# Tidying pass over the whole streaming-step kernel: the semaphore-count helper, constants, helper signatures, parameter names and the form of wait thresholds

A Trainium2 kernel in raw Bass, reviewed for correctness before it was run.

## The reference

~~~python
import math
import jax, jax.numpy as jnp
from jax import lax
import numpy as np
D_MODEL = 2048
BATCH = 1
SEQ = 512
DEPTH = 1
DEC_BATCH = 1
DEC_SEQ = 32
PAST_LEN = 256
CHUNK = 64
EPS = 1e-6
D_CONV = D_MODEL // 2
CONV_WIDTH = 31
CONV_STATE = CONV_WIDTH - 1
N_HEADS = 8
D_HEAD = 64
D_VHEAD = 2 * D_HEAD
D_ATTN = N_HEADS * D_VHEAD
ROPE_THETA = 10000.0
Q_BLOCK = 128
NEG_INF = -1e30
PEER_HEADS = 8
PEER_NKEYS = 128
PEER_EXPERTS = PEER_NKEYS * PEER_NKEYS
PEER_DKEY = 128
PEER_TOPK = 16
PEER_BLOCK = 128
OFF_GLU_A = 0
OFF_GLU_B = OFF_GLU_A + D_CONV
OFF_Q = OFF_GLU_B + D_CONV
OFF_K = OFF_Q + N_HEADS * 2 * D_HEAD
OFF_V = OFF_K + N_HEADS * 2 * D_HEAD
OFF_GATE_C = OFF_V + D_ATTN
OFF_GATE_A = OFF_GATE_C + D_MODEL
D_IN_PROJ = OFF_GATE_A + D_MODEL
kernel_name = "hybrid_conformer_diffattn_peer_stream_step"
def lambda_init(layer):
    return 0.8 - 0.6 * math.exp(-0.3 * layer)
def rms_norm(x, g):
    xf = x.astype(jnp.float32)
    y = xf * lax.rsqrt(jnp.mean(xf * xf, axis=-1, keepdims=True) + EPS)
    return (y * g.astype(jnp.float32)).astype(x.dtype)
def layer_norm(x, g, b):
    xf = x.astype(jnp.float32)
    mu = jnp.mean(xf, axis=-1, keepdims=True)
    var = jnp.mean(jnp.square(xf - mu), axis=-1, keepdims=True)
    y = (xf - mu) * lax.rsqrt(var + EPS)
    return (y * g.astype(jnp.float32) + b.astype(jnp.float32)).astype(x.dtype)
def rope(x, pos):
    half = D_HEAD // 2
    inv = ROPE_THETA ** (-jnp.arange(half, dtype=jnp.float32) / half)
    ang = pos.astype(jnp.float32)[:, None] * inv[None, :]
    cos = jnp.cos(ang)[:, None, None, :]
    sin = jnp.sin(ang)[:, None, None, :]
    xf = x.astype(jnp.float32)
    x1, x2 = xf[..., :half], xf[..., half:]
    return jnp.concatenate([x1 * cos - x2 * sin, x2 * cos + x1 * sin], axis=-1).astype(x.dtype)
def diff_core(q, k, v, mask, lam):
    s = jnp.einsum('bqhcd,bkhcd->bhcqk', q, k).astype(jnp.float32) * (D_HEAD ** -0.5)
    if mask is not None:
        s = jnp.where(mask[None, None, None], s, NEG_INF)
    p = jax.nn.softmax(s, axis=-1)
    a = p[:, :, 0] - lam * p[:, :, 1]
    return jnp.einsum('bhqk,bkhe->bqhe', a.astype(v.dtype), v)
def attn_branch(z, pos, k_past, v_past, p, lam_init):
    B_, T_, _ = z.shape
    q = z[..., OFF_Q:OFF_K].reshape(B_, T_, N_HEADS, 2, D_HEAD)
    k = z[..., OFF_K:OFF_V].reshape(B_, T_, N_HEADS, 2, D_HEAD)
    v = z[..., OFF_V:OFF_GATE_C].reshape(B_, T_, N_HEADS, D_VHEAD)
    q = rope(rms_norm(q, p['q_norm_g']), pos)
    k = rope(rms_norm(k, p['k_norm_g']), pos)
    f32 = jnp.float32
    lam = (jnp.exp(jnp.sum(p['lambda_q1'].astype(f32) * p['lambda_k1'].astype(f32)))
           - jnp.exp(jnp.sum(p['lambda_q2'].astype(f32) * p['lambda_k2'].astype(f32)))
           + lam_init)
    if k_past is None:
        nb = T_ // Q_BLOCK
        qb = jnp.moveaxis(q.reshape(B_, nb, Q_BLOCK, N_HEADS, 2, D_HEAD), 1, 0)
        k_chunk = jnp.arange(T_) // CHUNK
        def blk(args):
            qi, i = args
            q_chunk = (i * Q_BLOCK + jnp.arange(Q_BLOCK)) // CHUNK
            mask = k_chunk[None, :] <= q_chunk[:, None]
            return diff_core(qi, k, v, mask, lam)
        o = lax.map(blk, (qb, jnp.arange(nb)))
        o = jnp.moveaxis(o, 0, 1).reshape(B_, T_, N_HEADS, D_VHEAD)
    else:
        k_all = jnp.concatenate([k_past, k], axis=1)
        v_all = jnp.concatenate([v_past, v], axis=1)
        o = diff_core(q, k_all, v_all, None, lam)
    o = rms_norm(o, p['subln_g']) * (1.0 - lam_init)
    return o.reshape(B_, T_, D_ATTN), k, v
def conv_branch(z, conv_hist, p):
    glu = z[..., OFF_GLU_A:OFF_GLU_B] * jax.nn.sigmoid(z[..., OFF_GLU_B:OFF_Q])
    u = jnp.concatenate([conv_hist.astype(glu.dtype), glu], axis=1)
    w = p['conv_dw_w'].reshape(CONV_WIDTH, 1, D_CONV).astype(u.dtype)
    c = lax.conv_general_dilated(u, w, window_strides=(1,), padding='VALID',
                                 dimension_numbers=('NWC', 'WIO', 'NWC'),
                                 feature_group_count=D_CONV)
    c = c + p['conv_dw_b']
    c = layer_norm(c, p['conv_ln_g'], p['conv_ln_b'])
    c = c * jax.nn.sigmoid(c)
    return c @ p['w_conv_out'], u[:, -CONV_STATE:]
def peer(h, w_pq, sub_k1, sub_k2, u_tab, v_tab):
    B_, T_, D = h.shape
    flat = h.reshape(-1, D)
    n = flat.shape[0]
    nblk = -(-n // PEER_BLOCK)
    flat = jnp.pad(flat, ((0, nblk * PEER_BLOCK - n), (0, 0)))
    f32 = jnp.float32
    half = PEER_DKEY // 2
    def blk(xb):
        q = (xb @ w_pq).reshape(PEER_BLOCK, PEER_HEADS, PEER_DKEY).astype(f32)
        s1 = jnp.einsum('thd,nd->thn', q[..., :half], sub_k1.astype(f32))
        s2 = jnp.einsum('thd,nd->thn', q[..., half:], sub_k2.astype(f32))
        v1, i1 = lax.top_k(s1, PEER_TOPK)
        v2, i2 = lax.top_k(s2, PEER_TOPK)
        cand = (v1[..., :, None] + v2[..., None, :]).reshape(PEER_BLOCK, PEER_HEADS, PEER_TOPK * PEER_TOPK)
        cidx = (i1[..., :, None] * PEER_NKEYS + i2[..., None, :]).reshape(PEER_BLOCK, PEER_HEADS, PEER_TOPK * PEER_TOPK)
        sc, j = lax.top_k(cand, PEER_TOPK)
        idx = jnp.take_along_axis(cidx, j, axis=-1)
        g = jax.nn.softmax(sc, axis=-1)
        ue = u_tab[idx]
        ve = v_tab[idx]
        a = jnp.einsum('td,thkd->thk', xb, ue).astype(f32)
        wgt = (g * jax.nn.gelu(a, approximate=False)).astype(xb.dtype)
        return jnp.einsum('thk,thkd->td', wgt, ve)
    out = lax.map(blk, flat.reshape(nblk, PEER_BLOCK, D))
    return out.reshape(-1, D)[:n].reshape(B_, T_, D)
def layer(x, pos, conv_hist, k_past, v_past, p, lam_init):
    h = rms_norm(x, p['norm1_g'])
    z = h @ p['w_in']
    conv_out, conv_state = conv_branch(z, conv_hist, p)
    attn_o, k_new, v_new = attn_branch(z, pos, k_past, v_past, p, lam_init)
    attn_out = attn_o @ p['w_attn_out']
    merged = (jax.nn.sigmoid(z[..., OFF_GATE_C:OFF_GATE_A]) * conv_out
              + jax.nn.sigmoid(z[..., OFF_GATE_A:D_IN_PROJ]) * attn_out)
    x = x + merged @ p['w_out']
    h2 = rms_norm(x, p['norm2_g'])
    x = x + peer(h2, p['peer_wq'], p['peer_k1'], p['peer_k2'], p['peer_u'], p['peer_v'])
    return x, k_new, v_new, conv_state
def setup_inputs(seed: int = 0) -> dict:
    key = jax.random.key(seed)
    ks = jax.random.split(key, 32)
    nrm = jax.random.normal
    f = jnp.float32
    L = DEPTH
    return {
        'x_prompt': nrm(ks[0], (BATCH, SEQ, D_MODEL), f),
        'x_sample': nrm(ks[1], (DEC_BATCH, DEC_SEQ, D_MODEL), f),
        'cache_attn_k': nrm(ks[2], (L, DEC_BATCH, PAST_LEN, N_HEADS, 2, D_HEAD), f),
        'cache_attn_v': nrm(ks[3], (L, DEC_BATCH, PAST_LEN, N_HEADS, D_VHEAD), f),
        'state_conv': nrm(ks[4], (L, DEC_BATCH, CONV_STATE, D_CONV), f) * 0.5,
        'norm1_g': 1.0 + 0.02 * nrm(ks[5], (L, D_MODEL), f),
        'w_in': nrm(ks[6], (L, D_MODEL, D_IN_PROJ), f) * D_MODEL ** -0.5,
        'conv_dw_w': nrm(ks[7], (L, CONV_WIDTH, D_CONV), f) * CONV_WIDTH ** -0.5,
        'conv_dw_b': 0.02 * nrm(ks[8], (L, D_CONV), f),
        'conv_ln_g': 1.0 + 0.02 * nrm(ks[9], (L, D_CONV), f),
        'conv_ln_b': 0.02 * nrm(ks[10], (L, D_CONV), f),
        'w_conv_out': nrm(ks[11], (L, D_CONV, D_MODEL), f) * D_CONV ** -0.5,
        'q_norm_g': 1.0 + 0.02 * nrm(ks[12], (L, D_HEAD), f),
        'k_norm_g': 1.0 + 0.02 * nrm(ks[13], (L, D_HEAD), f),
        'lambda_q1': 0.1 * nrm(ks[14], (L, D_HEAD), f),
        'lambda_k1': 0.1 * nrm(ks[15], (L, D_HEAD), f),
        'lambda_q2': 0.1 * nrm(ks[16], (L, D_HEAD), f),
        'lambda_k2': 0.1 * nrm(ks[17], (L, D_HEAD), f),
        'subln_g': 1.0 + 0.02 * nrm(ks[18], (L, D_VHEAD), f),
        'w_attn_out': nrm(ks[19], (L, D_ATTN, D_MODEL), f) * D_ATTN ** -0.5,
        'w_out': nrm(ks[20], (L, D_MODEL, D_MODEL), f) * D_MODEL ** -0.5,
        'norm2_g': 1.0 + 0.02 * nrm(ks[21], (L, D_MODEL), f),
        'peer_wq': nrm(ks[22], (L, D_MODEL, PEER_HEADS * PEER_DKEY), f) * D_MODEL ** -0.5,
        'peer_k1': nrm(ks[23], (L, PEER_NKEYS, PEER_DKEY // 2), f) * (PEER_DKEY // 2) ** -0.5,
        'peer_k2': nrm(ks[24], (L, PEER_NKEYS, PEER_DKEY // 2), f) * (PEER_DKEY // 2) ** -0.5,
        'peer_u': nrm(ks[25], (L, PEER_EXPERTS, D_MODEL), f) * D_MODEL ** -0.5,
        'peer_v': nrm(ks[26], (L, PEER_EXPERTS, D_MODEL), f) * 0.5,
    }
def reference(x_prompt, x_sample, cache_attn_k, cache_attn_v, state_conv,
              norm1_g, w_in, conv_dw_w, conv_dw_b, conv_ln_g, conv_ln_b, w_conv_out,
              q_norm_g, k_norm_g, lambda_q1, lambda_k1, lambda_q2, lambda_k2, subln_g,
              w_attn_out, w_out, norm2_g, peer_wq, peer_k1, peer_k2, peer_u, peer_v):
    pos_p = jnp.arange(x_prompt.shape[1])
    pos_s = x_sample.shape[1] * 0 + PAST_LEN + jnp.arange(x_sample.shape[1])
    xp, xs = x_prompt, x_sample
    kp_l, vp_l, cp_l, ksl, vsl, csl = [], [], [], [], [], []
    for l in range(DEPTH):
        p = dict(norm1_g=norm1_g[l], w_in=w_in[l], conv_dw_w=conv_dw_w[l], conv_dw_b=conv_dw_b[l],
                 conv_ln_g=conv_ln_g[l], conv_ln_b=conv_ln_b[l], w_conv_out=w_conv_out[l],
                 q_norm_g=q_norm_g[l], k_norm_g=k_norm_g[l], lambda_q1=lambda_q1[l],
                 lambda_k1=lambda_k1[l], lambda_q2=lambda_q2[l], lambda_k2=lambda_k2[l],
                 subln_g=subln_g[l], w_attn_out=w_attn_out[l], w_out=w_out[l], norm2_g=norm2_g[l],
                 peer_wq=peer_wq[l], peer_k1=peer_k1[l], peer_k2=peer_k2[l],
                 peer_u=peer_u[l], peer_v=peer_v[l])
        li = lambda_init(l)
        zero_hist = jnp.zeros((xp.shape[0], CONV_STATE, D_CONV), xp.dtype)
        xp, kp, vp, cp = layer(xp, pos_p, zero_hist, None, None, p, li)
        xs, ks_, vs_, cs_ = layer(xs, pos_s, state_conv[l], cache_attn_k[l], cache_attn_v[l], p, li)
        kp_l.append(kp); vp_l.append(vp); cp_l.append(cp)
        ksl.append(ks_); vsl.append(vs_); csl.append(cs_)
    k_prompt = jnp.stack(kp_l); v_prompt = jnp.stack(vp_l); conv_prompt = jnp.stack(cp_l)
    k_sample = jnp.stack(ksl); v_sample = jnp.stack(vsl); conv_sample = jnp.stack(csl)
    return (xp, xs, k_prompt, v_prompt, conv_prompt, k_sample, v_sample, conv_sample)
_drawn_inputs = setup_inputs
def setup_inputs(seed=0):
    import zlib
    import numpy as np
    out = dict(_drawn_inputs(seed))
    spreads = {}
    factors = {'conv_ln_g': 7.93,
     'conv_ln_b': 8.538,
     'lambda_q1': 3.953,
     'subln_g': 2.691,
     'q_norm_g': 2.923,
     'k_norm_g': 2.78,
     'norm2_g': 2.754}
    for name, (base, spread) in spreads.items():
        noise = np.random.default_rng([zlib.crc32(name.encode()), seed]).standard_normal(out[name].shape)
        drawn = base * np.exp(spread * noise) if base else spread * noise
        out[name] = __import__('jax').numpy.asarray(drawn.astype(out[name].dtype))
    for name, factor in factors.items():
        out[name] = (out[name] * factor).astype(out[name].dtype)
    return out
~~~

## The kernel before

This version passed the check below.

Parts that the change does not touch are left out, as marked.

~~~python
import numpy as np
import concourse.bass as bass
from concourse import mybir
from concourse.alu_op_type import AluOpType as ALU
from contextlib import ExitStack
F32 = mybir.dt.float32
F32R = mybir.dt.float32r
U32 = mybir.dt.uint32
ACT = mybir.ActivationFunctionType
AX = mybir.AxisListType
P = 128
TP, TS = 512, 32
T = TP + TS
HT = T // 2
PAST = 256
DM = 2048
NH = 8
DH = 64
KD = DM // P
KC = 8
TAPS = 31
HIST = TAPS - 1
CHUNK = 64
EPS = 1e-6
LAM0 = 0.8 - 0.6
TOPK = 16
NKEY = 128
UNITW = 2048
NZ, NA, NC_, NO, NQ, NU, NV = 72, 8, 8, 16, 8, 128, 128
U_ATT = NZ
U_OUT = NZ + NA + NC_
U_PQ = U_OUT + NO
U_PU = U_PQ + NQ
U_PV = U_PU + NU
UNITS = U_PV + NV
ZPH = 9
QT = TP // P
STEPS = QT + 1
GRP = 8
NGRP = NKEY // GRP
GB = 16
NGB = T // GB
TOPK_UNITS = 8
TT = 5
LN_PIECE = 4
C_COS, C_SIN, C_ID, C_BLK, C_PERM, C_ONES, C_NEG, C_END = np.cumsum([0, TP, TP, P, P, P, P, 64]).tolist()
L_IOTA, L_IOTA16, L_BLK16, L_END = np.cumsum([0, P, 16, P]).tolist()
(P_G1, P_G2, P_CW, P_CB, P_LG, P_LB, P_QG, P_KG, P_SUB, P_END) = np.cumsum(
    [0, KD, KD, NH * TAPS, NH, NH, NH, 1, 1, 1]).tolist()
S_EPS, S_NLAM, S_SUB, S_MX, S_NM, S_SUM, S_RC, S_C1, S_L, S_END = 0, 1, 2, 4, 6, 8, 10, 12, 14, 18
class Count:
    def __init__(self, sem):
        self.sem, self.base, self.n, self.trip = sem, 0, 0, None
    def by(self, ins, k=1):
        self.n += k
        return ins.then_inc(self.sem, k)
    def value(self):
        return self.base + self.n
    def loop(self, i, per):
        self.outer = self.base + self.n
        self.base, self.n, self.trip = i * per + self.outer, 0, per
    def endloop(self, rounds):
        assert self.n == self.trip, (self.n, self.trip)
        self.base, self.n = self.outer + rounds * self.trip, 0
def build(nc, w_all, x_t, consts, late, params, lams, keys_t, past_k, past_v, hist,
          y_t, k_t, v_n, cst_p, cst_s):
    ctx = ExitStack()
    with ctx:
        base = (nc.sbuf_base + 31) // 32 * 32
        top = nc.sbuf_usable_end
        class Area:
            def __init__(self, at, size):
                self.at, self.end = at, at + size
            def take(self, name, shape, dt=F32):
                n = int(np.prod(shape[1:])) * 4
                assert self.at + n <= self.end, (name, self.at + n - self.end)
                t = nc.alloc_sbuf_tensor_at(name, shape, dt, offset=self.at)
                self.at += (n + 31) // 32 * 32
                return t
        BIG = 2 * KD * T * 4
        HALF = BIG // 2
        X0, Y0 = base, base + BIG
        W0 = Y0 + BIG
        M0 = W0 + 6 * UNITW * 4
# ... lines 85 to 92 left out
        MT = misc.at
        MEND = top
# ... lines 95 to 156 left out
        GO = ag.at
# ... lines 158 to 180 left out
        pair = [ctx.enter_context(nc.psum_tensor(f"pair{i}", [P, 2, 512], F32)) for i in range(2)]
        S = ctx.enter_context(nc.psum_tensor("S", [P, 2, 512], F32))
        TO = ctx.enter_context(nc.psum_tensor("TO", [P, 2, 512], F32))
        PV = [p[:, :, 0:HT] for p in pair]
        SV, TOV = S[:, :, 0:HT], TO[:, :, 0:HT]
        def two(ap):
            return ap.rearrange("p (a b) -> p a b", a=2)
        gate_scr = nc.dram_tensor("gate_scr", (2 * KD, P, T), F32, kind="Internal").ap()
        x2_scr = nc.dram_tensor("x2_scr", (KD, P, T), F32, kind="Internal").ap()
        a_scr = nc.dram_tensor("a_scr", (NKEY, P, T), F32, kind="Internal").ap()
        g_scr = nc.dram_tensor("g_scr", (NGB, P, NKEY, GB), F32, kind="Internal").ap()
        def sem(name):
            return ctx.enter_context(nc.semaphore(name))
# ... lines 194 to 203 left out
        sq_ready, stat_ready, std_ready = sem("sq_ready"), sem("stat_ready"), sem("std_ready")
        rot_ready, rot_taken, norm_done = sem("rot_ready"), sem("rot_taken"), sem("norm_done")
        vt_ready, v_ready = sem("vt_ready"), sem("v_ready")
        k_stored, v_stored, gate_stored = sem("k_stored"), sem("v_stored"), [sem("gate_stored0"), sem("gate_stored1")]
        past_loaded, hist_loaded, glu_ready, conv_done, cstate_stored = (
            sem("past_loaded"), sem("hist_loaded"), sem("glu_ready"), sem("conv_done"), sem("cstate_stored"))
        sc_ready, nmax_ready, exp_done, a_ready = sem("sc_ready"), sem("nmax_ready"), sem("exp_done"), sem("a_ready")
        tr_ready, at_ready, av_ready, o_ready = sem("tr_ready"), sem("at_ready"), sem("av_ready"), sem("o_ready")
        mean_ready, csq_ready, var_ready, lnstd_ready = (
            sem("mean_ready"), sem("csq_ready"), sem("var_ready"), sem("lnstd_ready"))
# ... lines 214 to 227 left out
        acc_loaded = [sem(f"acc_loaded{i}") for i in range(4)]
        al_loaded, gl_loaded, w_prepped = sem("al_loaded"), sem("gl_loaded"), sem("w_prepped")
        acc_added, y_stored = sem("acc_added"), sem("y_stored")
        block = ctx.enter_context(nc.Block())
        @block.sync
        def _(sp):
            def load_w(pairno, slot):
                sp.dma_start(raw[:, slot, :], w_all[bass.ds(pairno * 2 + slot, 1)].rearrange("a p n -> p (a n)"))\
                    .then_inc(w_loaded[slot], 16)
            for s in (av_ready, conv_done, cstate_stored, norm_done, v_stored, tr_ready, exp_done, k_stored, sc_ready,
                      o_ready, at_ready, *gate_stored, *a_stored, *g_stored, *x2_stored):
                sp.sem_inc(s, 1)
            for i in range(4):
                sp.dma_start(xs[:, 4 * i:4 * i + 4, :], x_t[:, 4 * i:4 * i + 4, :]).then_inc(x_loaded[i], 16)
                if i == 1:
                    load_w(0, 0)
            load_w(0, 1)
            def z_loads(hp, last):
                for r in range(2):
                    h = hp * 2 + r
                    for i in range(ZPH):
                        n = r * ZPH + i
                        sp.wait_ge(lo_ready, hp * (2 * ZPH) + (n + 1))
                        load_w(hp * ZPH + (n // 2 + 1), n % 2)
                        if i == 1:
                            sp.wait_ge(av_ready, h * STEPS + 1)
                            sp.dma_start(pk[:, :], past_k[bass.ds(h, 1)].rearrange("a p n -> p (a n)"))\
                                .then_inc(past_loaded, 16)
                            sp.wait_ge(cstate_stored, h * 32 + 1)
                            sp.dma_start(pv[:, :, :], past_v[bass.ds(h, 1)].rearrange("a p b n -> p (a b) n"))\
                                .then_inc(past_loaded, 16)
                        if i == 2:
                            sp.wait_ge(conv_done, h + 1)
                            sp.dma_start(u[:, HIST + TP:HIST + TP + HIST],
                                         hist[bass.ds(h, 1)].rearrange("a p n -> p (a n)")).then_inc(hist_loaded, 16)
                        if i == 5:
                            sp.wait_ge(norm_done, h * 3 + 2 + 1)
                            sp.dma_start(k_t[bass.ds(h, 1)].rearrange("a p n -> p (a n)"), kn_t[:, :])\
                                .then_inc(k_stored, 16)
                            sp.wait_ge(v_ready, h + 1)
                            sp.dma_start(v_n[0:TP, bass.ds(h, 1), :].rearrange("(b p) a n -> p b (a n)", p=P), v_tok[:, :, :])\
                                .then_inc(v_stored, 16)
                            sp.dma_start(v_n[TP:T, bass.ds(h, 1), :].rearrange("p a n -> p (a n)"), v_smp[0:TS, :])\
                                .then_inc(v_stored, 16)
                        if i == 7:
                            sp.wait_ge(glu_ready, h + 1)
                            sp.dma_start(cst_p[bass.ds(h, 1)].rearrange("a p n -> p (a n)"), u[:, TP:TP + HIST])\
                                .then_inc(cstate_stored, 16)
                            o = HIST + TP + TS
                            sp.dma_start(cst_s[bass.ds(h, 1)].rearrange("a p n -> p (a n)"), u[:, o:o + HIST])\
                                .then_inc(cstate_stored, 16)
            with sp.Fori(0, NH // 2) as hp:
                z_loads(hp, False)
            sp.wait_ge(gate_stored[0], 16 * 2 * NH + 1)
            sp.wait_ge(gate_stored[1], 16 * 2 * NH + 1)
            sp.wait_ge(av_ready, NH * STEPS + 1)
            sp.wait_ge(conv_done, NH + 1)
            sp.wait_ge(cstate_stored, 32 * NH + 1)
            sp.wait_ge(v_stored, 32 * NH + 1)
            def merge_loads(v, gate0, tile0):
                for n in range(2):
                    sp.wait_ge(lo_ready, v * 2 + (n + 1 + NZ + tile0 // 2))
                    load_w(v + ((NZ + tile0 // 2) // 2 + 1), n)
                    for k in range(2):
                        ct = v * 4 + (2 * n + k)
# ... lines 293 to 330 left out
            for s in x2_stored:
                sp.wait_ge(s, 16 * KD // 2 + 1)
            sp.wait_ge(w_prepped, GRP)
            for s in a_stored:
                sp.wait_ge(s, 16 * GRP + 1)
# ... lines 336 to 345 left out
            for s in a_stored:
                sp.wait_ge(s, 16 * NU // 2 + 1)
            sp.wait_ge(w_prepped, 2 * GRP)
            load_ag(2)
            with sp.Fori(1, NGRP - 2) as g:
                for n in range(GRP):
                    sp.wait_ge(lo_ready, g * GRP + (n + 1 + U_PV))
                    load_w(g * (GRP // 2) + (U_PV // 2 + 1 + n // 2), n % 2)
                sp.wait_ge(w_prepped, g * GRP + 2 * GRP)
                load_ag(g + 2)
            for n in range(2 * GRP - 2):
# ... lines 357 to 389 left out
        def _(act):
# ... lines 391 to 412 left out
            def std(inv_n):
                act.activation(rstd[:, :], SV, ACT.Sqrt, scale=inv_n, bias=sm[:, S_EPS:S_EPS + 1]).then_inc(std_ready, 1)
            def z_slot(hp, r, i):
                h = hp * 2 + r
                n = r * ZPH + i
                j = n % 2
                un = hp * (2 * ZPH) + n
                def next_hi():
                    act.wait_ge(unit_done, un + 1)
                    hi(hp * ZPH + (n // 2 + 1), j)
                if i >= 5:
                    next_hi()
                act.wait_ge(zb_full, un + 3)
                if i in (0, 1):
                    m = h * 3 + i
                    act.wait_ge(norm_done, m + 1)
                    act.wait_ge(conv_done, h + 1)
                    act.activation(sq[:, :], zb[:, j, :], ACT.Square).then_inc(sq_ready, 1)
# ... lines 431 to 445 left out
                own.by(act.activation(v_tok[:, :, :].rearrange("p b n -> p (b n)"), TO[:, 0, :], ACT.Copy))
                act.activation(v_smp[0:TS, :], TO[0:TS, 1, 0:P], ACT.Copy).then_inc(v_ready, 1)
            def att_exp(g, i):
                pr = TS if i == QT else P
                keys = PAST + TS if i == QT else (i + 1) * P
                act.wait_ge(nmax_ready, g + 1)
                act.wait_ge(tr_ready, g + 1)
                for c in range(2):
                    ins = act.activation(e[0:pr, c, 0:keys], S[0:pr, c, 0:keys], ACT.Exp, scale=DH ** -0.5,
                                         bias=sm[0:pr, S_NM + c:S_NM + c + 1], accum_out=sm[0:pr, S_SUM + c:S_SUM + c + 1])
                    (own.by(ins) if c == 0 else ins.then_inc(exp_done, 1))
            def att_at(g, i):
                act.wait_ge(tr_ready, g + 1 + 1)
                act.wait_ge(av_ready, g + 1)
                if i < QT:
                    act.activation(a_t[:, 0:(i + 1) * P], TO[:, 0, 0:(i + 1) * P], ACT.Copy).then_inc(at_ready, 1)
                else:
                    own.by(act.activation(a_t[:, 0:2 * TS], TO[:, 0, 0:2 * TS], ACT.Copy))
                    act.activation(a_t[0:TS, 2 * TS:3 * TS], TO[0:TS, 0, 2 * TS:3 * TS], ACT.Copy).then_inc(at_ready, 1)
            def att_o(h, g, i):
                w = TS if i == QT else P
                act.wait_ge(av_ready, g + 1 + 1)
                if i == 0:
                    act.wait_ge(norm_done, h * 3 + 1)
                act.activation(oraw[:, i * P:i * P + w], TO[:, 1, 0:w], ACT.Copy).then_inc(o_ready, 1)
                if i == QT:
                    act.wait_ge(o_ready, g + 1 + 1)
                    act.wait_ge(norm_done, h * 3 + 2 + 1)
                    act.activation(sq[:, :], oraw[:, :], ACT.Square).then_inc(sq_ready, 1)
            per = 2 * (1 + STEPS + 1)
            with act.Fori(0, NH // 2) as hp:
                own.loop(hp, per)
                for r in range(2):
                    h = hp * 2 + r
                    for i in range(ZPH):
                        s = i - 3
                        g = h * STEPS + s
                        if s > 0:
                            att_o(h, g - 1, s - 1)
                        if 0 <= s < STEPS:
# ... lines 486 to 489 left out
                        if s == STEPS:
                            act.wait_ge(stat_ready, h * 3 + 4)
                            std(1.0 / P)
                        z_slot(hp, r, i)
            own.endloop(NH // 2)
            act.wait_ge(unit_done, NZ)
# ... lines 496 to 572 left out
        def _(dve):
            V = nc.vector
# ... lines 575 to 582 left out
            for k in range(KD):
# ... lines 584 to 587 left out
                V.scalar_tensor_tensor(h_lo[:, k, :], xs[:, k, :], par[:, P_G1 + k:P_G1 + k + 1],
                                       h_hi[:, k, :].bitcast(F32), ALU.mult, ALU.subtract).then_inc(xlo_ready, 1)
            own.by(V.tensor_scalar(sm[:, S_SUB:S_SUB + 1], par[:, P_SUB:P_SUB + 1], 1.0 - LAM0, None, ALU.mult))
            own.by(V.tensor_tensor(lam_sb[:, 0:2, :], lam_sb[:, 0:2, :], lam_sb[:, 2:4, :], ALU.mult))
# ... lines 592 to 594 left out
            own.by(V.reciprocal(rs1[:, :], rs1[:, :]))
            own.by(V.tensor_tensor(sm[:, S_NLAM:S_NLAM + 1], sm[:, S_L + 3:S_L + 4], sm[:, S_L + 2:S_L + 3], ALU.subtract))
            settle()
            own.by(V.tensor_scalar(sm[:, S_NLAM:S_NLAM + 1], sm[:, S_NLAM:S_NLAM + 1], -LAM0, None, ALU.add))
            settle()
            def evac(hp, r, i):
                h = hp * 2 + r
                j = (r + i) % 2
                dve.wait_ge(unit_done, hp * (2 * ZPH) + (r * ZPH + i + 1))
                if i == 0:
                    dve.wait_ge(gate_stored[0], h * 32 + 1)
# ... lines 606 to 623 left out
            def rope(h, i):
# ... lines 625 to 633 left out
                V.tensor_tensor(sq[:, TP:T], TO[:, 1, t0:HT], cst[:, s0 + PAST:s0 + PAST + TS], ALU.mult).then_inc(rot_taken, 1)
                dve.wait_ge(rot_taken, h * 2 + (i + 1))
                own.by(V.tensor_tensor(xg[:, :], xg[:, :], sq[:, :], ALU.add))
                settle()
                if i == 0:
                    dve.wait_ge(sc_ready, h * STEPS + 1)
                else:
                    dve.wait_ge(k_stored, h * 16 + 1)
                V.tensor_tensor((kn_t if i else q_t)[:, :], xg[:, :], rstd[:, :], ALU.mult).then_inc(norm_done, 1)
            def att_max(g, i):
                pr = TS if i == QT else P
                keys = PAST + TS if i == QT else (i + 1) * P
                dve.wait_ge(sc_ready, g + 1 + 1)
                own.by(V.tensor_reduce(sm[0:pr, S_MX:S_MX + 2], S[0:pr, :, 0:keys], AX.X, ALU.max))
                settle()
                dve.wait_ge(exp_done, g + 1)
                V.tensor_scalar(sm[0:pr, S_NM:S_NM + 2], sm[0:pr, S_MX:S_MX + 2], -(DH ** -0.5), None, ALU.mult)\
                    .then_inc(nmax_ready, 1)
            def att_mix(g, i):
                pr = TS if i == QT else P
                keys = PAST + TS if i == QT else (i + 1) * P
                dve.wait_ge(exp_done, g + 1 + 1)
                own.by(V.reciprocal(sm[0:pr, S_RC:S_RC + 2], sm[0:pr, S_SUM:S_SUM + 2]))
                settle()
                own.by(V.tensor_scalar(e[0:pr, 0, 0:keys], e[0:pr, 0, 0:keys], sm[0:pr, S_RC:S_RC + 1], None, ALU.mult))
                own.by(V.tensor_tensor(sm[0:pr, S_C1:S_C1 + 1], sm[0:pr, S_RC + 1:S_RC + 2], sm[0:pr, S_NLAM:S_NLAM + 1], ALU.mult))
                settle()
                V.scalar_tensor_tensor(e[0:pr, 0, 0:keys], e[0:pr, 1, 0:keys], sm[0:pr, S_C1:S_C1 + 1],
                                       e[0:pr, 0, 0:keys], ALU.mult, ALU.add).then_inc(a_ready, 1)
            def glu(h, j):
                dve.wait_ge(z_taken, h * 7 + 3)
                dve.wait_ge(hist_loaded, h * 16 + 16)
                a, b = zb[:, 1 - j, :], zb[:, j, :]
                own.by(V.scalar_tensor_tensor(u[:, HIST:HIST + TP], b[:, 0:TP], 1.0, a[:, 0:TP], ALU.add, ALU.mult))
# ... lines 668 to 687 left out
            def o_norm(h):
# ... lines 689 to 697 left out
                V.scalar_tensor_tensor(o_lo[:, bass.ds(h, 1), :].rearrange("p a n -> p (a n)"), oraw[:, :], sub,
                                       ohi.bitcast(F32), ALU.mult, ALU.subtract).then_inc(norm_done, 1)
            per_head = 2 * 6 + 4 * STEPS + 1 + (2 * TAPS - 1) + 3
            with dve.Fori(0, NH // 2) as hp:
                own.loop(hp, 2 * per_head)
                for r in range(2):
                    h = hp * 2 + r
                    g = h * STEPS
                    evac(hp, r, 0)
                    rope(h, 0)
                    evac(hp, r, 1)
                    rope(h, 1)
                    evac(hp, r, 2)
                    for s in range(2):
                        att_max(g + s, s)
                        att_mix(g + s, s)
                        evac(hp, r, s + 3)
                    glu(h, (r + 4) % 2)
                    taps(h, 0, 2)
# ... lines 717 to 727 left out
            own.endloop(NH // 2)
            dve.wait_ge(av_ready, NH * STEPS + 1)
            dve.wait_ge(v_stored, NH * 32 + 1)
            dve.wait_ge(cstate_stored, NH * 32 + 1)
# ... lines 732 to 758 left out
            with dve.Fori(0, NA // 4) as v:
                own.loop(v, 8)
                for n in range(2):
                    for k in range(2):
# ... lines 763 to 772 left out
                        V.scalar_tensor_tensor(c_lo[:, bass.ds(ct, 1), :].rearrange("p a n -> p (a n)"), ly[:, :], 0.5,
                                               chi.bitcast(F32), ALU.mult, ALU.subtract).then_inc(cn_ready, 1)
                        dve.wait_ge(cn_ready, ct + 1)
            own.endloop(NA // 4)
            with dve.Fori(0, NC_ // 2) as v:
                own.loop(v, 8)
                for n in range(2):
                    for k in range(2):
# ... lines 781 to 792 left out
                        V.tensor_tensor(m_lo[:, bass.ds(ct, 1), :].rearrange("p a n -> p (a n)"), ly[:, :], mhi.bitcast(F32),
                                        ALU.subtract).then_inc(merged_ready, 1)
                        dve.wait_ge(merged_ready, ct + 1)
            own.endloop(NC_ // 2)
            own.by(V.memset(osum[:, :], 0.0))
            settle()
            with dve.Fori(0, NO // 2) as v:
                own.loop(v, 6)
                for n in range(2):
# ... lines 802 to 813 left out
                    V.scalar_tensor_tensor(h2_lo[:, bass.ds(ct, 1), :].rearrange("p a n -> p (a n)"), x2[:, n, :], g2,
                                           hhi.bitcast(F32), ALU.mult, ALU.subtract).then_inc(h2_ready, 1)
                    own.by(V.tensor_tensor(osum[:, :], osum[:, :], osq[:, :], ALU.add))
                    settle()
# ... lines 818 to 833 left out
            for tt in range(TT):
# ... lines 835 to 873 left out
                own.by(V.tensor_tensor(ssub[:, :].rearrange("p (h k) -> p h k", h=NH), sel[:, :, :],
                                       sel[:, :, 0:1].broadcast_to([P, NH, TOPK]), ALU.subtract))
                settle()
                own.by(V.tensor_copy(jf[:, :, :], jab[:, :, :]))
# ... lines 878 to 901 left out
            settle()
            own.by(V.tensor_tensor(e_t[:, :], e_t[:, :], g_hi[:, :].bitcast(F32), ALU.subtract))
            settle()
            def one_hot(v, gq):
# ... lines 906 to 912 left out
                ins.then_inc(oh_ready, 1)
            def g_round(v, more):
                for gq in range(8):
                    b = gq // 4
# ... lines 917 to 922 left out
                    own.by(V.tensor_copy(dst, part[:, :, 0, :]))
                    settle()
                    V.tensor_tensor(dst, dst, part[:, :, 1, :], ALU.add).then_inc(grp_taken, 1)
                    if more or gq < 6:
                        one_hot(v, gq + 2)
            one_hot(0, 0)
            one_hot(0, 1)
            with dve.Fori(0, NGB // 2 - 1) as v:
                own.loop(v, 8)
                g_round(v, True)
            own.endloop(NGB // 2 - 1)
            g_round(NGB // 2 - 1, False)
            def prep(par_, c):
                a = a_st[:, c, :]
                own.by(V.tensor_tensor(a.rearrange("p (b n) -> p b n", n=GB), a.rearrange("p (b n) -> p b n", n=GB),
                                       gl_st[:, :, c, :], ALU.mult))
                settle()
                own.by(V.tensor_copy(wt_hi[par_][:, c, :], a))
                settle()
                V.tensor_tensor(wt_lo[par_][:, c, :], a, wt_hi[par_][:, c, :].bitcast(F32), ALU.subtract).then_inc(w_prepped, 1)
            def add(q, d, k):
                dve.wait_ge(tile_done, q + (2 * KD + 1))
                V.tensor_tensor(two(acc[:, d, :]), PV[k], two(acc[:, d, :]), ALU.add).then_inc(acc_added, 1)
            dve.wait_ge(al_loaded, 16)
            dve.wait_ge(gl_loaded, 16)
            for c in range(GRP):
                prep(0, c)
            dve.wait_ge(unit_done, NZ + NO + NQ + NU)
            def group(g, par_, more):
                for n in range(GRP):
                    for k in range(2):
                        q = g * KD + (2 * n + k)
                        if par_ == 0 and k == 0 and n % 2 == 0:
                            dve.wait_ge(acc_loaded[n // 2], 16)
                        dve.wait_ge(acc_added, q + 1)
                        add(q, 2 * n + k, k)
                    if more and 3 <= n < 7:
                        if n == 3:
                            dve.wait_ge(al_loaded, g * 16 + 32)
                            dve.wait_ge(gl_loaded, g * 16 + 32)
                        prep(1 - par_, 2 * (n - 3))
                        prep(1 - par_, 2 * (n - 3) + 1)
            with dve.Fori(0, NGRP // 2 - 1) as v:
                own.loop(v, 4 * GRP)
                group(v * 2, 0, True)
                group(v * 2 + 1, 1, True)
            own.endloop(NGRP // 2 - 1)
            group(NGRP - 2, 0, True)
            group(NGRP - 1, 1, False)
        @block.tensor
        def _(pe):
            mm = nc.tensor.matmul
            def product(out, slot, w0, ks, rhs_hi, rhs_lo, hooks=None):
                last = None
                n = len(ks)
                for x, k in enumerate(ks):
                    wh = w_hi[:, slot, (w0 + x) * P:(w0 + x + 1) * P]
                    wl = w_lo[:, slot, (w0 + x) * P:(w0 + x + 1) * P]
                    for y, (a, b) in enumerate(((wh, rhs_hi), (wh, rhs_lo), (wl, rhs_hi))):
                        for f in range(2):
                            last = mm(out[:, f, :], a, b[:, k, f * HT:(f + 1) * HT],
                                      start=(x == 0 and y == 0), stop=(x == n - 1 and y == 2))
                    if hooks and x in hooks:
                        hooks[x]()
                return last
            ident = cst[:, C_ID:C_ID + P]
            blk = cst[:, C_BLK:C_BLK + P]
# ... lines 990 to 992 left out
            def spread(out, m, src, start=True, stop=True):
                for f in range(2):
                    last = mm(out[:, f, 0:HT], m, src[:, f * HT:(f + 1) * HT], start=start, stop=stop)
                return last
            pe.wait_ge(const_loaded, 48)
            for k in range(KD):
                if k % 2:
                    pe.wait_ge(xsq_pool, k // 2 + 1)
                else:
                    pe.wait_ge(xsq_dve if k % 4 else xsq_act, k // 4 + 1)
                last = spread(S, ones, xsq[:, k, :], start=(k == 0), stop=(k == KD - 1))
            last.then_inc(stat_ready, 1)
            pe.wait_ge(xlo_ready, KD)
            def stats(h, i):
                pe.wait_ge(sq_ready, h * 3 + (i + 1))
                pe.wait_ge(std_ready, h * 3 + (i + 2))
                if i == 2:
                    pe.wait_ge(exp_done, h * STEPS + STEPS + 1)
                spread(S, ones if i == 2 else blk, sq).then_inc(stat_ready, 1)
            def rot(h, i):
                pe.wait_ge(z_taken, h * 7 + (i + 1))
                if i == 0:
                    pe.wait_ge(o_ready, h * STEPS + 1)
                else:
                    pe.wait_ge(rot_taken, h * 2 + i)
                spread(TO, perm, xg).then_inc(rot_ready, 1)
            def values(h, j):
                pe.wait_ge(zb_full, h * ZPH + 5)
                pe.wait_ge(rot_taken, h * 2 + 2)
                for b in range(QT):
                    nc.tensor.transpose(TO[:, 0, b * P:(b + 1) * P], zb[:, j, b * P:(b + 1) * P], ident)
                nc.tensor.transpose(TO[0:TS, 1, 0:P], zb[:, j, TP:T], ident).then_inc(vt_ready, 1)
            def carry(out):
                mm(out, ident, ident[:, 0:2], start=True, stop=True)
            def scores(h, i):
                g = h * STEPS + i
                if i == 0:
                    pe.wait_ge(norm_done, h * 3 + 2 + 1)
                    pe.wait_ge(std_ready, h * 3 + 4)
                else:
                    pe.wait_ge(exp_done, g + 1)
                if i == QT:
                    pe.wait_ge(past_loaded, h * 32 + 32)
                    carry(S[:, 0, 510:512])
                for c in range(2):
                    d = slice(c * DH, (c + 1) * DH)
                    if i < QT:
                        mm(S[:, c, 0:(i + 1) * P], q_t[d, i * P:(i + 1) * P], kn_t[d, 0:(i + 1) * P], start=True, stop=False)
                        last = mm(S[:, c, i * P + CHUNK:(i + 1) * P], blk[0:1, :], neg, start=False, stop=True)
                    else:
                        mm(S[0:TS, c, 0:PAST], q_t[d, TP:T], pk[d, :], start=True, stop=True)
                        last = mm(S[0:TS, c, PAST:PAST + TS], q_t[d, TP:T], kn_t[d, TP:T], start=True, stop=True)
                last.then_inc(sc_ready, 1)
            def weights_t(h, i):
                g = h * STEPS + i
                pe.wait_ge(a_ready, g + 1)
                if i == 0:
                    pe.wait_ge(v_ready, h + 1)
                pe.wait_ge(at_ready, g + 1)
                if i == QT:
                    carry(TO[:, 0, 510:512])
                if i < QT:
                    for b in range(i + 1):
                        last = nc.tensor.transpose(TO[:, 0, b * P:(b + 1) * P], e[:, 0, b * P:(b + 1) * P], ident)
                else:
                    for b in range(2):
                        nc.tensor.transpose(TO[:, 0, b * TS:(b + 1) * TS], e[0:TS, 0, b * P:(b + 1) * P], ident[0:TS, 0:TS])
                    last = nc.tensor.transpose(TO[0:TS, 0, 2 * TS:3 * TS], e[0:TS, 0, PAST:PAST + TS], ident[0:TS, 0:TS])
                last.then_inc(tr_ready, 1)
            def mix_values(h, i):
                g = h * STEPS + i
                pe.wait_ge(at_ready, g + 1 + 1)
                pe.wait_ge(o_ready, g + 1)
                if i < QT:
                    for b in range(i + 1):
                        last = mm(TO[:, 1, 0:P], v_tok[:, b, :], a_t[:, b * P:(b + 1) * P], start=(b == 0), stop=(b == i))
                else:
                    for b in range(2):
                        mm(TO[:, 1, 0:TS], pv[:, b, :], a_t[:, b * TS:(b + 1) * TS], start=(b == 0), stop=False)
                    last = mm(TO[:, 1, 0:TS], v_smp[0:TS, :], a_t[0:TS, 2 * TS:3 * TS], start=False, stop=True)
                last.then_inc(av_ready, 1)
            def head_hooks(h, r):
                at = {(1, 1): lambda: stats(h, 0), (1, 2): lambda: rot(h, 0),
                      (2, 1): lambda: stats(h, 1), (2, 2): lambda: rot(h, 1),
# ... lines 1077 to 1085 left out
            def order(hooks, i):
                return {4 * q + 3: hooks[(i, q)] for q in range(4) if (i, q) in hooks}
            with pe.Fori(0, NH // 2) as hp:
                for r in range(2):
                    hooks = head_hooks(hp * 2 + r, r)
                    for i in range(ZPH):
                        n = r * ZPH + i
                        un = hp * (2 * ZPH) + n
                        pe.wait_ge(lo_ready, un + 1)
                        pe.wait_ge(zb_full, un + 1)
# ... lines 1096 to 1098 left out
            for k in range(KC):
                last = spread(S, ones, c_all[:, k, :], start=(k == 0), stop=(k == KC - 1))
            last.then_inc(mean_ready, 1)
            pe.wait_ge(zb_full, NZ + 2)
            pe.wait_ge(norm_done, 3 * NH + 1)
            def merge_unit(v, n, unit0, rhs_hi, rhs_lo, hooks=None):
                pe.wait_ge(lo_ready, v * 2 + (n + 1 + NZ + unit0))
                for k in range(2):
                    pe.wait_ge(m_taken, v * 4 + (2 * n + k + 1 + 2 * unit0))
                    product(PV[k], n, KC * k, range(KC), rhs_hi, rhs_lo, hooks and hooks[k]).then_inc(tile_done, 1)
            with pe.Fori(0, NA // 4) as v:
                for n in range(2):
# ... lines 1111 to 1158 left out
            for tt in range(TT):
# ... lines 1160 to 1162 left out
                for s, bank in ((0, S), (1, TO)):
                    d = slice(s * DH, (s + 1) * DH)
                    for h in range(NH):
                        last = mm(bank[0:w, h // 4, (h % 4) * P:(h % 4 + 1) * P], qp[d, h, tt * P:tt * P + w], ksb[d, :],
                                  start=True, stop=True)
                last.then_inc(scores_ready, 1)
                with pe.Fori(0, TOPK_UNITS // 2 - 1) as v:
                    for n in range(2):
                        u_unit(v + tt * TOPK_UNITS // 2, n)
                def choices_t():
                    pe.wait_ge(chosen, tt + 1)
                    for x, src in enumerate((ssub[:, :], isel[:, 0, :], isel[:, 1, :])):
                        last = nc.tensor.transpose(S[:, 0, x * P:x * P + w], src[0:w, :], ident[0:w, 0:w])
                    last.then_inc(chosen_t, 1)
                def gate_sums():
                    pe.wait_ge(chosen_taken, TT)
# ... lines 1179 to 1183 left out
            with pe.Fori(0, NGB // 2) as v:
                for b in range(2):
                    for n in range(2):
                        def gates(x, b=b, n=n):
# ... lines 1188 to 1194 left out
                            if t == 3:
                                last.then_inc(grp_done, 1)
                        u_unit(v * 2 + (v0 + b), n, {2 * x + 1: (lambda x=x, g=gates: g(x)) for x in range(8)})
            v1 = v0 + NGB
# ... lines 1199 to 1202 left out
            with pe.Fori(0, NGRP // 2) as v:
                for b in range(2):
                    pe.wait_ge(w_prepped, v * (2 * GRP) + (b + 1) * GRP)
                    for n in range(GRP):
                        pe.wait_ge(lo_ready, v * (2 * GRP) + (b * GRP + n + 1 + U_PV))
                        for k in range(2):
                            pe.wait_ge(acc_added, v * (2 * KD) + (b * KD + 2 * n + k + 1))
                            last = None
                            for c in range(GRP):
                                o = (c * 2 + k) * P
                                wh, wl = w_hi[:, n % 2, o:o + P], w_lo[:, n % 2, o:o + P]
                                for y, (a, r_) in enumerate(((wh, wt_hi), (wh, wt_lo), (wl, wt_hi))):
                                    for f in range(2):
                                        last = mm(PV[k][:, f, :], a, r_[b][:, c, f * HT:(f + 1) * HT],
                                                  start=(c == 0 and y == 0), stop=(c == GRP - 1 and y == 2))
                            last.then_inc(tile_done, 1)
def _constants():
    half = DH // 2
    inv = (10000.0 ** (-np.arange(half, dtype=np.float32) / half)).astype(np.float32)
    ang = np.arange(TP, dtype=np.float32)[None, :] * np.tile(inv, P // half)[:, None]
# ... lines 1223 to 1246 left out
def kernel(**inputs):
# ... lines 1248 to 1267 left out
    params = np.concatenate([
# ... lines 1269 to 1271 left out
        np.tile(a["q_norm_g"][0], 2)[:, None], np.tile(a["k_norm_g"][0], 2)[:, None], a["subln_g"][0][:, None]], axis=1)
# ... lines 1273 to 1283 left out
    aps = {k: nc.dram_tensor(k, v.shape, mybir.dt.from_np(v.dtype), kind="ExternalInput").ap() for k, v in arrays.items()}
    aps |= {k: nc.dram_tensor(k, s, F32, kind="ExternalOutput").ap() for k, s in outs.items()}
# ... lines 1286 to 1295 left out
~~~

## The change

The edit cleans up a working kernel without altering its schedule. An unused constant and an unused argument of `z_loads` are dropped, and the `Count` helper keeps its per-trip total in `per`, set when a loop opens. The parity argument of `prep` and `group` gets a readable name, and wait thresholds written as `+ 1 + 1` or `+ 2 + 1` are folded into one constant.

~~~diff
--- before.py
+++ after.py
@@ -41,28 +41,27 @@
 GB = 16
 NGB = T // GB
 TOPK_UNITS = 8
 TT = 5
-LN_PIECE = 4
 C_COS, C_SIN, C_ID, C_BLK, C_PERM, C_ONES, C_NEG, C_END = np.cumsum([0, TP, TP, P, P, P, P, 64]).tolist()
 L_IOTA, L_IOTA16, L_BLK16, L_END = np.cumsum([0, P, 16, P]).tolist()
 (P_G1, P_G2, P_CW, P_CB, P_LG, P_LB, P_QG, P_KG, P_SUB, P_END) = np.cumsum(
     [0, KD, KD, NH * TAPS, NH, NH, NH, 1, 1, 1]).tolist()
 S_EPS, S_NLAM, S_SUB, S_MX, S_NM, S_SUM, S_RC, S_C1, S_L, S_END = 0, 1, 2, 4, 6, 8, 10, 12, 14, 18
 class Count:
     def __init__(self, sem):
-        self.sem, self.base, self.n, self.trip = sem, 0, 0, None
+        self.sem, self.base, self.n = sem, 0, 0
     def by(self, ins, k=1):
         self.n += k
         return ins.then_inc(self.sem, k)
     def value(self):
         return self.base + self.n
     def loop(self, i, per):
-        self.outer = self.base + self.n
-        self.base, self.n, self.trip = i * per + self.outer, 0, per
+        self.outer, self.per = self.base + self.n, per
+        self.base, self.n = i * per + self.outer, 0
     def endloop(self, rounds):
-        assert self.n == self.trip, (self.n, self.trip)
-        self.base, self.n = self.outer + rounds * self.trip, 0
+        assert self.n == self.per, (self.n, self.per)
+        self.base, self.n = self.outer + rounds * self.per, 0
 def build(nc, w_all, x_t, consts, late, params, lams, keys_t, past_k, past_v, hist,
           y_t, k_t, v_n, cst_p, cst_s):
     ctx = ExitStack()
     with ctx:
@@ -241,9 +240,9 @@
                 sp.dma_start(xs[:, 4 * i:4 * i + 4, :], x_t[:, 4 * i:4 * i + 4, :]).then_inc(x_loaded[i], 16)
                 if i == 1:
                     load_w(0, 0)
             load_w(0, 1)
-            def z_loads(hp, last):
+            def z_loads(hp):
                 for r in range(2):
                     h = hp * 2 + r
                     for i in range(ZPH):
                         n = r * ZPH + i
@@ -260,9 +259,9 @@
                             sp.wait_ge(conv_done, h + 1)
                             sp.dma_start(u[:, HIST + TP:HIST + TP + HIST],
                                          hist[bass.ds(h, 1)].rearrange("a p n -> p (a n)")).then_inc(hist_loaded, 16)
                         if i == 5:
-                            sp.wait_ge(norm_done, h * 3 + 2 + 1)
+                            sp.wait_ge(norm_done, h * 3 + 3)
                             sp.dma_start(k_t[bass.ds(h, 1)].rearrange("a p n -> p (a n)"), kn_t[:, :])\
                                 .then_inc(k_stored, 16)
                             sp.wait_ge(v_ready, h + 1)
                             sp.dma_start(v_n[0:TP, bass.ds(h, 1), :].rearrange("(b p) a n -> p b (a n)", p=P), v_tok[:, :, :])\
@@ -276,9 +275,9 @@
                             o = HIST + TP + TS
                             sp.dma_start(cst_s[bass.ds(h, 1)].rearrange("a p n -> p (a n)"), u[:, o:o + HIST])\
                                 .then_inc(cstate_stored, 16)
             with sp.Fori(0, NH // 2) as hp:
-                z_loads(hp, False)
+                z_loads(hp)
             sp.wait_ge(gate_stored[0], 16 * 2 * NH + 1)
             sp.wait_ge(gate_stored[1], 16 * 2 * NH + 1)
             sp.wait_ge(av_ready, NH * STEPS + 1)
             sp.wait_ge(conv_done, NH + 1)
@@ -454,24 +453,24 @@
                     ins = act.activation(e[0:pr, c, 0:keys], S[0:pr, c, 0:keys], ACT.Exp, scale=DH ** -0.5,
                                          bias=sm[0:pr, S_NM + c:S_NM + c + 1], accum_out=sm[0:pr, S_SUM + c:S_SUM + c + 1])
                     (own.by(ins) if c == 0 else ins.then_inc(exp_done, 1))
             def att_at(g, i):
-                act.wait_ge(tr_ready, g + 1 + 1)
+                act.wait_ge(tr_ready, g + 2)
                 act.wait_ge(av_ready, g + 1)
                 if i < QT:
                     act.activation(a_t[:, 0:(i + 1) * P], TO[:, 0, 0:(i + 1) * P], ACT.Copy).then_inc(at_ready, 1)
                 else:
                     own.by(act.activation(a_t[:, 0:2 * TS], TO[:, 0, 0:2 * TS], ACT.Copy))
                     act.activation(a_t[0:TS, 2 * TS:3 * TS], TO[0:TS, 0, 2 * TS:3 * TS], ACT.Copy).then_inc(at_ready, 1)
             def att_o(h, g, i):
                 w = TS if i == QT else P
-                act.wait_ge(av_ready, g + 1 + 1)
+                act.wait_ge(av_ready, g + 2)
                 if i == 0:
                     act.wait_ge(norm_done, h * 3 + 1)
                 act.activation(oraw[:, i * P:i * P + w], TO[:, 1, 0:w], ACT.Copy).then_inc(o_ready, 1)
                 if i == QT:
-                    act.wait_ge(o_ready, g + 1 + 1)
-                    act.wait_ge(norm_done, h * 3 + 2 + 1)
+                    act.wait_ge(o_ready, g + 2)
+                    act.wait_ge(norm_done, h * 3 + 3)
                     act.activation(sq[:, :], oraw[:, :], ACT.Square).then_inc(sq_ready, 1)
             per = 2 * (1 + STEPS + 1)
             with act.Fori(0, NH // 2) as hp:
                 own.loop(hp, per)
@@ -642,18 +641,18 @@
                 V.tensor_tensor((kn_t if i else q_t)[:, :], xg[:, :], rstd[:, :], ALU.mult).then_inc(norm_done, 1)
             def att_max(g, i):
                 pr = TS if i == QT else P
                 keys = PAST + TS if i == QT else (i + 1) * P
-                dve.wait_ge(sc_ready, g + 1 + 1)
+                dve.wait_ge(sc_ready, g + 2)
                 own.by(V.tensor_reduce(sm[0:pr, S_MX:S_MX + 2], S[0:pr, :, 0:keys], AX.X, ALU.max))
                 settle()
                 dve.wait_ge(exp_done, g + 1)
                 V.tensor_scalar(sm[0:pr, S_NM:S_NM + 2], sm[0:pr, S_MX:S_MX + 2], -(DH ** -0.5), None, ALU.mult)\
                     .then_inc(nmax_ready, 1)
             def att_mix(g, i):
                 pr = TS if i == QT else P
                 keys = PAST + TS if i == QT else (i + 1) * P
-                dve.wait_ge(exp_done, g + 1 + 1)
+                dve.wait_ge(exp_done, g + 2)
                 own.by(V.reciprocal(sm[0:pr, S_RC:S_RC + 2], sm[0:pr, S_SUM:S_SUM + 2]))
                 settle()
                 own.by(V.tensor_scalar(e[0:pr, 0, 0:keys], e[0:pr, 0, 0:keys], sm[0:pr, S_RC:S_RC + 1], None, ALU.mult))
                 own.by(V.tensor_tensor(sm[0:pr, S_C1:S_C1 + 1], sm[0:pr, S_RC + 1:S_RC + 2], sm[0:pr, S_NLAM:S_NLAM + 1], ALU.mult))
@@ -931,38 +930,38 @@
                 own.loop(v, 8)
                 g_round(v, True)
             own.endloop(NGB // 2 - 1)
             g_round(NGB // 2 - 1, False)
-            def prep(par_, c):
+            def prep(parity, c):
                 a = a_st[:, c, :]
                 own.by(V.tensor_tensor(a.rearrange("p (b n) -> p b n", n=GB), a.rearrange("p (b n) -> p b n", n=GB),
                                        gl_st[:, :, c, :], ALU.mult))
                 settle()
-                own.by(V.tensor_copy(wt_hi[par_][:, c, :], a))
-                settle()
-                V.tensor_tensor(wt_lo[par_][:, c, :], a, wt_hi[par_][:, c, :].bitcast(F32), ALU.subtract).then_inc(w_prepped, 1)
+                own.by(V.tensor_copy(wt_hi[parity][:, c, :], a))
+                settle()
+                V.tensor_tensor(wt_lo[parity][:, c, :], a, wt_hi[parity][:, c, :].bitcast(F32), ALU.subtract).then_inc(w_prepped, 1)
             def add(q, d, k):
                 dve.wait_ge(tile_done, q + (2 * KD + 1))
                 V.tensor_tensor(two(acc[:, d, :]), PV[k], two(acc[:, d, :]), ALU.add).then_inc(acc_added, 1)
             dve.wait_ge(al_loaded, 16)
             dve.wait_ge(gl_loaded, 16)
             for c in range(GRP):
                 prep(0, c)
             dve.wait_ge(unit_done, NZ + NO + NQ + NU)
-            def group(g, par_, more):
+            def group(g, parity, more):
                 for n in range(GRP):
                     for k in range(2):
                         q = g * KD + (2 * n + k)
-                        if par_ == 0 and k == 0 and n % 2 == 0:
+                        if parity == 0 and k == 0 and n % 2 == 0:
                             dve.wait_ge(acc_loaded[n // 2], 16)
                         dve.wait_ge(acc_added, q + 1)
                         add(q, 2 * n + k, k)
                     if more and 3 <= n < 7:
                         if n == 3:
                             dve.wait_ge(al_loaded, g * 16 + 32)
                             dve.wait_ge(gl_loaded, g * 16 + 32)
-                        prep(1 - par_, 2 * (n - 3))
-                        prep(1 - par_, 2 * (n - 3) + 1)
+                        prep(1 - parity, 2 * (n - 3))
+                        prep(1 - parity, 2 * (n - 3) + 1)
             with dve.Fori(0, NGRP // 2 - 1) as v:
                 own.loop(v, 4 * GRP)
                 group(v * 2, 0, True)
                 group(v * 2 + 1, 1, True)
@@ -1026,9 +1025,9 @@
                 mm(out, ident, ident[:, 0:2], start=True, stop=True)
             def scores(h, i):
                 g = h * STEPS + i
                 if i == 0:
-                    pe.wait_ge(norm_done, h * 3 + 2 + 1)
+                    pe.wait_ge(norm_done, h * 3 + 3)
                     pe.wait_ge(std_ready, h * 3 + 4)
                 else:
                     pe.wait_ge(exp_done, g + 1)
                 if i == QT:
@@ -1060,9 +1059,9 @@
                     last = nc.tensor.transpose(TO[0:TS, 0, 2 * TS:3 * TS], e[0:TS, 0, PAST:PAST + TS], ident[0:TS, 0:TS])
                 last.then_inc(tr_ready, 1)
             def mix_values(h, i):
                 g = h * STEPS + i
-                pe.wait_ge(at_ready, g + 1 + 1)
+                pe.wait_ge(at_ready, g + 2)
                 pe.wait_ge(o_ready, g + 1)
                 if i < QT:
                     for b in range(i + 1):
                         last = mm(TO[:, 1, 0:P], v_tok[:, b, :], a_t[:, b * P:(b + 1) * P], start=(b == 0), stop=(b == i))
~~~

## The check

The check is the build for the chip, then a run in the instruction-level simulator with its race detector on. The run must end, and the outputs must be finite and agree with the reference within bounds. The ways it can end:

A. it passes
B. a data race: two accesses to the same memory (SBUF, PSUM or DRAM) that nothing orders, a PSUM bank conflict among them
C. a semaphore race: a wait that different increments can meet, or an increment or clear that is not ordered with a wait and can change what the wait sees
D. deadlock or hang: instructions wait on each other for ever, whether the build finds the cycle, the simulator stops, or the run times out
E. NaN or inf turns up in an output or on the way
F. wrong values: finite, but they differ from the reference by more than the check allows
G. a read of memory that was never written or still holds another tile's data, or an access out of bounds
H. the build refuses the kernel: no space, an operand or instruction that the hardware rules do not allow, or a check of the builder such as low-precision accumulation
I. the chip stops the program with an error

## The review, before the run

The edit touches no operand, tile, bank or instruction order. What can break is a wait threshold, the arithmetic of `Count`, or a name that no longer resolves.

**Wait thresholds, old against new.**
- `norm_done`: `h * 3 + 2 + 1` becomes `h * 3 + 3` in `z_loads`, `att_o` and `scores`. The SP preamble adds 1, and each head raises the semaphore three times (q, k, o_norm). For h = 0 the wait is 3: the preset plus q and k. For h = 7 it is 24 = 1 + 21 + 2. Both match the old form.
- `tr_ready` and `av_ready` in `att_at` and `att_o`, `at_ready` in `mix_values`, `sc_ready` in `att_max`, and `exp_done` in `att_mix` go from `g + 1 + 1` to `g + 2`. With the preset of 1, each still waits for the increment of its own step g. For g = 39 (h = 7, i = 4) both forms give 41.
- The lagging waits are untouched, for example `exp_done, g + 1` in `att_max` and `av_ready, g + 1` in `att_at`. The buffers that these waits protect (`S`, `TO`, `e`, `a_t` and the `S_NM` columns of `sm` among them) therefore keep their reuse distance.
- `h` and `g` are loop-register expressions. Folding two added constants gives the same value with no more register work.

**`Count`.**
- `loop` evaluates `self.base + self.n` into `outer` before it overwrites `base`, as before. `base` becomes `i * per + outer`, and `n` becomes 0.
- `endloop` asserts `n == per` and sets `base = outer + rounds * per`, as before.
- Three visible trip totals confirm the assertion:
  - ACT uses `2 * (1 + STEPS + 1)` = 14, and per head there is 1 own in the value copy, 5 exps at c == 0 and 1 in `att_at` at QT, so 7.
  - The final DVE loop uses `4 * GRP` = 32, from two groups of eight `prep` calls with two `own.by` each.
  - The gate loop uses 8, and `g_round` has one `own.by` for each of eight gq.
- No visible line reads `trip` outside the class.
- No visible loops on one counter nest, so one `outer` and one `per` suffice.

**Parity rename.**
- `prep` and `group` are fully visible. All uses are renamed: `wt_hi[parity]`, `wt_lo[parity]`, `parity == 0` and both `1 - parity` calls.
- Calls are positional: `prep(0, c)` and `group(v * 2, 0, True)`.
- The new name does not shadow the parameter tile `par`.
- Buffer alternation is unchanged. Group g consumes `wt_*[g % 2]` while the other half is prepared. PE still waits on `w_prepped, v * (2 * GRP) + (b + 1) * GRP`.

**`z_loads(hp)`.** The body is shown whole and never reads `last`. Its one visible call is updated. The `last` in the tensor block is a separate local.

**Removal of `LN_PIECE`.** This deserves the least trust, because parts of the normalization code are left out. A remaining use would be a NameError while building. No visible line names it. The visible LayerNorm mean loop on PE runs over `range(KC)` in whole tiles, with no pieces. The removal sits beside that of another dead argument, so a leftover from an earlier version is the likely reading.

**Races, PSUM, memory, numerics.**
- No instruction gains or loses a `then_inc`, and no `settle()` is removed. The order in each engine stream is the same.
- PSUM start/stop flags, DMA sources and destinations, and SBUF offsets are identical. The allocation code does not use the changed names where it is visible.
- No dtype, scale or activation changes, so the outputs should match those of the version that passed.

Chances: A 96, B 0.5, C 0.5, D 0.5, E 0.2, F 0.5, G 0.2, H 1.5, I 0.1.

Forecast: A.

## The result

The version passed the check.

## Which parts matter

Each of these was run through the same check:

- the change without its part at lines 45 to 64 (from `LN_PIECE = 4`) of the kernel before: passed the check
- the change without its part at lines 458 to 473 (from `act.wait_ge(tr_ready, g + 1 + 1)`) of the kernel before: passed the check

## Why

The edit passed because every changed expression gives the number it gave before, and no instruction, operand or `then_inc` moved. The risk lies in how little slack those numbers have.

**Attention thresholds.** The SP preamble presets `av_ready`, `norm_done`, `tr_ready`, `exp_done`, `sc_ready`, `o_ready` and `at_ready` with `sp.sem_inc(s, 1)`. After step g each per-step semaphore stands at 1 + (g + 1) = g + 2. That is what `act.wait_ge(tr_ready, g + 2)` asks for, and `g + 1 + 1` asked for the same.

- One lower, g + 1, is met as soon as step g - 1 has ended. ACT could then copy `TO[:, 0, ...]` into `a_t` while PE still transposes into it: a race on that bank. Not run.
- One higher, g + 3, would hang. In ACT's stream the wait in `att_at` for step g stands before the increment of `at_ready` for that step. In PE's stream `weights_t` for step g has ended, and `weights_t` for step g + 1, whose increment the wait would need, stands later behind `pe.wait_ge(at_ready, g + 1)`, which is g + 2 in terms of the earlier step. ACT would wait for PE's transposes of step g + 1, and PE for ACT's copy of step g. Not run.

**`o_ready` in `att_o`.** At `i == QT` ACT waits on its own increment, `act.wait_ge(o_ready, g + 2)`, before the `Square` reads `oraw`. Preset plus steps 0 to g gives g + 2. One lower would drop the ordering between the last copy and the read. Not run.

**`norm_done, h * 3 + 3`.** Each head adds three: two from `rope`, one from `o_norm`. For h = 0 the value 3 is the preset plus q plus k, so `scores` and the store of `kn_t` start after k is written. A 2 would be met after q alone. Not run.

**`Count`.** `loop` reads `self.base + self.n` into `outer` in a statement that stands before `base` and `n` are overwritten. Had the two statements been swapped, `i * per + self.outer` would read `outer` before it is set for this loop: an AttributeError while building at a counter's first loop, since `__init__` does not set it, and the value of the previous loop at a later one. Not run. `endloop` asserts `self.n == self.per` while building. The visible totals agree:
- 14 for ACT: 2 heads × (1 + 5 + 1);
- 8 for `g_round`: one per gq;
- 32 for the last DVE loop: 2 groups × 8 `prep` × 2.

**Names.** `prep` and `group` are renamed throughout and called by position. `z_loads` never read `last`. A read of `LN_PIECE` anywhere the build executes would have stopped it with a NameError, and the version built.

**The runs.** The whole change passed. It also passed with the old constant and helper put back, and with the old thresholds in the part at lines 458 to 473 put back. Old and new forms are therefore interchangeable under the check in those two places. The other parts were not run separately; the arithmetic and the pass of the whole carry them.

**What stays open.** All the runs pass, so none shows that any threshold is the smallest safe one. The bodies of `settle` and of the other left-out code are covered only by the pass as a whole.

## On a chip

The edit leaves operands, order and wait values as they were, by the code, so it adds no new question for a chip. The simulator pass reported no two engines in one PSUM bank and quadrant whose accesses nothing orders, but it is no chip run. The Trainium skill, "PSUM — Partial Sum Buffer", says the hardware does not arbitrate an overlap there: it raises an error and may return wrong data. No chip run is shown.

## The review in hindsight

The forecast was right. The deciding step was to compare both forms of the thresholds it lists, preset included, with numbers for some: 3 and 24 for `norm_done`, 41 at g = 39. With that went the check that `loop` saves `outer` before overwriting `base`.

There is one real gap. The list of folded waits names `tr_ready`, `av_ready`, `at_ready`, `sc_ready` and `exp_done`, but leaves out `act.wait_ge(o_ready, g + 2)` in `att_o`. It is the one folded wait where ACT waits on its own last copy before it reads `oraw`. It is equal to the old form, so the outcome stands, but a slip there would have gone unseen.

Putting the least trust in `LN_PIECE` was sensible: like the removal of the field `trip`, it was a deletion that the visible lines could not fully close, and the build closed it.

## What to carry to other kernels

When an edit only rewrites wait thresholds, list every changed wait from the diff and evaluate the old and new forms at the first and last trip, with any preset increment counted in. For a counter helper, check that the value saved at loop entry is read before the fields are reset, and recount the increments of a trip against the declared total. For a deleted constant or argument, search for remaining uses, since a use that the build reaches stops it.
